# A change to a kernel

A Trainium2 kernel in Tile for eight cores. Each change is traced through the code before it is run; then its result is given, and at the end why.

## The inputs

From the reference program:

~~~python
D_MODEL = 1024
BATCH = 1
SEQ = 256
DEPTH = 2
CTX_LEN = 256
GRID_W = 64
N_HEADS = 8
Q_LORA = 384
KV_LORA = 256
QK_NOPE = 64
QK_ROPE = 32
V_DIM = 64
QK_DIM = QK_NOPE + QK_ROPE
ROPE_BASE = 10000.0
Q_BLOCK = 128
F_GROUPS = 4
F_GROUP_W = 128
F_WIDTH = F_GROUPS * F_GROUP_W
RNN_WIDTH = 512
RNN_HEADS = 8
RNN_BLOCK = RNN_WIDTH // RNN_HEADS
RNN_CONV = 4
LRU_C = 8.0
D_FF = 2816
FFN_CONV = 3
N_BRANCH = 3
N_MOD = 6
EPS = 1e-6
IN_SIZES = (Q_LORA, KV_LORA, QK_ROPE, F_WIDTH, RNN_WIDTH, RNN_WIDTH, N_BRANCH * D_MODEL)
D_IN = Q_LORA + KV_LORA + QK_ROPE + F_WIDTH + 2 * RNN_WIDTH + N_BRANCH * D_MODEL
kernel_name = 'hybrid_mla_fnet_rglru_prefix_dit'
~~~

The reference program's inputs, by name, type and shape, before any split over the cores:

~~~text
x: bfloat16 [1, 256, 1024]
c: bfloat16 [1, 1024]
ctx: bfloat16 [1, 256, 1024]
c_ctx: bfloat16 [1024]
w_ada: bfloat16 [2, 1024, 6144]
b_ada: bfloat16 [2, 6144]
norm_mix: bfloat16 [2, 1024]
norm_ffn: bfloat16 [2, 1024]
w_in: bfloat16 [2, 1024, 5280]
q_norm: bfloat16 [2, 384]
kv_norm: bfloat16 [2, 256]
w_uq: bfloat16 [2, 384, 8, 96]
w_ukv: bfloat16 [2, 256, 8, 128]
w_o_attn: bfloat16 [2, 512, 1024]
w_o_fourier: bfloat16 [2, 512, 1024]
rnn_conv_w: bfloat16 [2, 4, 512]
rnn_conv_b: bfloat16 [2, 512]
rg_w_a: bfloat16 [2, 2, 8, 64, 64]
rg_b_a: bfloat16 [2, 2, 512]
rg_w_x: bfloat16 [2, 2, 8, 64, 64]
rg_b_x: bfloat16 [2, 2, 512]
rg_lambda: bfloat16 [2, 2, 512]
w_o_rnn: bfloat16 [2, 512, 1024]
w_out: bfloat16 [2, 1024, 1024]
w_up: bfloat16 [2, 1024, 5632]
ffn_conv_w: bfloat16 [2, 3, 5632]
ffn_conv_b: bfloat16 [2, 5632]
w_down: bfloat16 [2, 2816, 1024]
final_norm: bfloat16 [1024]
~~~

## The kernel

This version passes the check below. Parts that the changes do not touch are left out, as marked.

~~~python
from contextlib import ExitStack
import numpy as np
import ml_dtypes
import concourse.bass as bass
import concourse.tile as tile
from concourse import mybir
AF = mybir.ActivationFunctionType
ALU = mybir.AluOpType
AX = mybir.AxisListType
F32 = mybir.dt.float32
BF = mybir.dt.bfloat16
I32 = mybir.dt.int32
HF = mybir.dt.float16
GROUPS = [list(range(8))]
ALL = ("core_a", "core_b", "hbm")
T = 256
EPS = 1e-6
MT = (128, 128, 96)
def input_shard_spec():
    return {
        "c": (None, ALL), "c_ctx": (ALL,), "w_ada": (None, ALL, None),
        "w_uq": (None, None, ALL, None), "w_ukv": (None, None, ALL, None),
        "w_o_attn": (None, None, ALL), "w_o_fourier": (None, None, ALL),
        "w_o_rnn": (None, None, ALL), "w_out": (None, None, ALL),
        "w_down": (None, ALL, None),
        "rg_w_a": (None, None, ALL, None, None), "rg_w_x": (None, None, ALL, None, None),
        "norm_ffn": (None, ALL), "rnn_conv_w": (None, None, ALL), "rnn_conv_b": (None, ALL),
        "rg_b_a": (None, None, ALL), "rg_b_x": (None, None, ALL), "rg_lambda": (None, None, ALL),
        "final_norm": (ALL,),
    }
VROWS = {}
# ... lines 32 to 39 left out
VFIN = _n
NV = _n + 1
# ... lines 42 to 61 left out
    st = np.zeros((128, 64)); st[np.arange(64), np.arange(64)] = 1; st[64 + np.arange(64), np.arange(64)] = 1
    tab = np.concatenate([np.eye(128), selk, rot, st, rc, rs, dl], 1)
    return tab.astype(np.float16), cs.astype(np.float16)
TAB_ID, TAB_SELK, TAB_ROT, TAB_ST, TAB_RC, TAB_RS, TAB_DL = 0, 128, 224, 256, 320, 576, 832
def kernel(tc, ins, outs):
    with ExitStack() as ctx:
        _Kernel(tc, ins, outs, ctx).run()
class _Kernel:
    def __init__(self, tc, ins, outs, ctx):
        self.tc, self.nc, self.ins, self.out = tc, tc.nc, ins, outs[0]
# ... lines 72 to 76 left out
        self.st = [{}, {}]
        self.nuid = 0
        self.inflight = []
        self.hold = None
        self.kvl = None
        self.window = 4
        self.tiny_loads = []
        self.dffn = {}
    def const(self, name, shape, dt=BF):
        return self.cp.tile(shape, dt, name=name)
    SHARED = {"prx": "mf", "pd": "lg", "sq": "ub", "zg": "lg", "xt0": "gyy", "xt1": "gya", "rv": "tr", "fa": "gt", "xsq": "lg", "fo0": "gyy", "fo1": "gya"}
    def act(self, name, s, shape, dt=HF):
        self.nuid += 1
        return self.ap.tile(shape, dt, name=f"{name}{s}_{self.nuid}", tag=f"{self.SHARED.get(name, name)}{s}")
    def tmp(self, name, shape, dt=HF):
        return self.wk.tile(shape, dt, name=name, tag=name)
    def ps(self, shape, dt=F32, pool=None):
        self.nuid += 1
        pool = pool or self.pm
        tag = "mm" if pool is self.pm else "at"
        return pool.tile(shape, dt, name=f"ps{self.nuid}", tag=tag)
    def mms(self, out, pairs):
        n = len(pairs)
        for i, (a, b) in enumerate(pairs):
            self.nc.tensor.matmul(out, a, b, start=(i == 0), stop=(i == n - 1))
    def exchange(self, sends, stream):
        with self.tc.collective(replica_groups=GROUPS, shared_outs=[d for d, *_ in sends], sems=len(sends), stream=stream) as cc:
            for i, (d, src, kind, pat, sizes) in enumerate(sends):
                inc = cc.remote_dma_broadcast_einops(d, src, remote_sem=cc.sems[i], sizes=sizes, **{kind: pat})
                cc.wait_inc(cc.sems[i], inc, acquire=[d])
    def load(self, name, shape, src, dt=BF, tag=None, throttle=False):
        t = self.cp.tile(shape, dt, name=name, tag=tag or name)
        self.dma(t[:], src, throttle)
        return t
    def dma(self, out, src, throttle=True):
        i = self.nc.sync.dma_start(out=out, in_=src)
        if self.hold is not None:
            self.tc.add_manual_dep(i.ins, self.hold.ins.name, mybir.DependencyInfo(mybir.DependencyClass.Sync, mybir.DependencyReason.DATA),
                                   reason="held behind an exchange")
            self.hold = None
        if throttle:
            q = self.inflight
            if len(q) >= self.window:
                self.tc.add_manual_dep(i.ins, q[-self.window].ins.name, mybir.DependencyInfo(mybir.DependencyClass.Sync, mybir.DependencyReason.DATA),
# ... lines 121 to 126 left out
        nc, ins = self.nc, self.ins
# ... lines 128 to 150 left out
    def load_rest(self):
        nc, ins = self.nc, self.ins
        pid = self.pid = nc.sync.partition_id()
        self.half = nc.sync.snap(pid % 2)
        self.grp = nc.sync.snap(pid // 2)
        self.win = {}
        self.load_win(0, (0,))
        self.load_win(0, (2,))
        self.load_small(0)
        self.dma(self.tab[:, 128:832], self.tsrc[:, 128:832])
    def load_rest2(self):
        nc, ins, pid = self.nc, self.ins, self.pid
        tsrc, bsrc = self.tsrc, self.bsrc
        self.hold = self.latop
        self.window = 2
        self.load_win(0, (1,))
        self.window = 7
        self.load_vecs2()
        for i in (3, 6, 9):
            self.tiny_loads.append(dict(out=self.badaD[:, i:i + 1, :], in_=bsrc[:, i:i + 1, :]))
        self.load_win(0, (3,))
        self.dma(self.tab[:, 832:], tsrc[:, 832:])
        cst = nc.inline_tensor(self.cst, name="dftw")
        self.cs = self.load("cs", [128, 128], cst[bass.ds(self.half, 1), :, :].rearrange("h p c -> (h p) c"), HF, throttle=True)
        self.load_win(0, (4, 5))
        self.load_ada(0, 1)
        self.load_big(0, "o")
        self.xo = self.const("xo", [128, 4, 128])
        for s, nm in ((1, "x"), (0, "ctx")):
            self.dma(self.xo[:, 2 * s:2 * s + 2, :], ins[nm][0].rearrange("(i p) d -> p i d", p=128)[:, :, bass.ds(pid * 128, 128)])
        self.window = 3
        self.load_ada(1, 0)
        self.load_ada(1, 1)
    def load_ffn(self, hold):
        self.hold = hold
        self.window = 2
        self.load_big(0, "up")
        self.load_small(1)
        self.load_down(0)
    def load_next(self, hold):
        self.window = 2
        self.hold = hold
        self.load_win(1, (0, 2, 1))
        self.load_win(1, (3, 4, 5))
        self.load_down(1)
        self.load_big(1, "o")
        self.load_big(1, "up")
    def load_ada(self, l, h):
        wa = self.ins["w_ada"]
        n = 4 if h else 2
        t = self.wada[l][h] = self.cp.tile([128, 1024 * n], BF, name=f"wada{l}{h}", tag="wadaA" if not h else "wadaC" if l else "wadaB")
        for j in range(n):
            self.dma(t[:, 1024 * j:1024 * j + 1024], wa[l, :, 2048 * h + 1024 * j:2048 * h + 1024 * j + 1024])
    def load_win(self, l, which):
        pid = self.pid
        w = self.ins["w_in"][l].rearrange("(p t) c -> p t c", t=8)
        d = self.win.setdefault(l, {})
        for m in which:
            d[m] = self.const(f"win{l}{m}", [128, 8, 128])
            for t in (slice(0, 4), slice(4, 8)):
                if m == 2:
                    self.dma(d[2][:, t, 0:64], w[:, t, bass.ds(pid * 64 + 1184, 64)])
                    self.dma(d[2][:, t, 64:128], w[:, t, bass.ds(pid * 64 + 1696, 64)])
                else:
                    off = pid * 128 if m == 0 else self.grp * 128 + 672 if m == 1 else pid * 128 + 2208 + 1024 * (m - 3)
                    self.dma(d[m][:, t, :], w[:, t, bass.ds(off, 128)])
    def load_vecs(self):
        nc, ins = self.nc, self.ins
        V = self.vrow = self.const("vrow", [NV1, 128])
        nc.vector.memset(V[:], 0.0)
        def put(key, src, c0=0, c1=128):
            b, n = VROWS[key]
            nc.gpsimd.dma_start(out=V[b:b + 2 * n, c0:c1], in_=src)
# ... lines 224 to 230 left out
    def load_vecs2(self):
        nc, ins, pid = self.nc, self.ins, self.pid
        V = self.vrow2 = self.const("vrow2", [NV - NV1, 128])
        def put(key, src):
            b, n = VROWS[key]
            self.tiny_loads.append(dict(out=V[b - NV1:b - NV1 + 2 * n, :], in_=src))
# ... lines 237 to 244 left out
    def load_small(self, l):
        ins = self.ins
        if l == 0:
            self.wuq, self.wukv, self.wga, self.wgx = {}, {}, {}, {}
        th = True
        self.wga[l] = self.load(f"wga{l}", [64, 2, 64], ins["rg_w_a"][l].rearrange("d h i j -> i (d h) j"), throttle=th)
        self.wgx[l] = self.load(f"wgx{l}", [64, 2, 64], ins["rg_w_x"][l].rearrange("d h i j -> i (d h) j"), throttle=th)
        self.wuq[l] = self.load(f"wuq{l}", [128, 3, 96], ins["w_uq"][l].rearrange("(t p) h e -> p t (h e)", p=128), throttle=th)
        self.wukv[l] = self.load(f"wukv{l}", [128, 2, 128], ins["w_ukv"][l].rearrange("(t p) h e -> p t (h e)", p=128), throttle=th)
    def load_big(self, l, part):
        ins, pid = self.ins, self.pid
        if l == 0 and part == "o":
            self.wo, self.wout, self.wup, self.wdn = {}, {}, {}, {}
        if part == "o":
            self.wo[l] = [self.load(f"wo{l}{i}", [128, 4, 128], ins[k][l].rearrange("(p q) c -> p q c", q=4), throttle=True)
                          for i, k in enumerate(("w_o_attn", "w_o_fourier", "w_o_rnn"))]
            self.wout[l] = self.load(f"wout{l}", [128, 8, 128], ins["w_out"][l].rearrange("(p t) c -> p t c", t=8), throttle=True)
        else:
            up = ins["w_up"][l].rearrange("(p t) c -> p t c", t=8)
            self.wup[l] = [self.const(f"wup{l}{h}", [128, 8, 352]) for h in range(2)]
            for h in (1, 0):
                for t in (0, 2, 4, 6):
                    self.dma(self.wup[l][h][:, t:t + 2, :], up[:, t:t + 2, bass.ds(pid * 352 + 2816 * h, 352)])
    def load_down(self, l):
        ins = self.ins
        self.wdn[l] = self.cp.tile([128, 3, 1024], BF, name=f"wdn{l}", tag="wadaB" if l else "wdn0")
        for t in range(2):
            self.dma(self.wdn[l][:, t, :], ins["w_down"][l, 128 * t:128 * t + 128, :])
        self.dma(self.wdn[l][0:96, 2, :], ins["w_down"][l, 256:352, :])
# ... lines 274 to 289 left out
    def table(self, f):
        self.nc.scalar.activation(self.warm[:], self.warm[:], f)
    def filler(self, n):
        ps = self.ps([128, 512])
        for _ in range(n):
            self.nc.tensor.matmul(ps[:], self.zero[:, 0:128], self.zero[:], start=True, stop=True)
    def rsqrt(self, parts, n, tag):
        nc = self.nc
        x = self.tmp(f"{tag}x", [128, n], F32)
        for lo, hi, src, sc in parts:
            nc.vector.tensor_scalar(out=x[:, lo:hi], in0=src, scalar1=sc, scalar2=EPS, op0=ALU.mult, op1=ALU.add)
        y = self.tmp(f"{tag}y", [128, n], F32)
        nc.gpsimd.tensor_tensor(out=y[:], in0=x[:], in1=self.mhalf[:, 0:n], op=ALU.pow)
        return y
    def diag2(self, cols, tag):
        d = self.tmp(tag, [128, 2, 128])
        for i in range(2):
            self.nc.vector.tensor_scalar(out=d[:, i, :], in0=self.ident, scalar1=cols[:, i:i + 1], scalar2=None, op0=ALU.mult)
        return d
    def vec(self, key, l, i=0, p0=0, p1=128):
        b, n = VROWS[key]
        k = b + l * n + i
        return self.vcol[p0:p1, k:k + 1]
# ... lines 313 to 326 left out
    def prep_vecs(self):
        nc = self.nc
        ps = self.ps([128, NV1], pool=self.pa)
        nc.tensor.matmul(ps[:], self.vrow[:], self.ident[0:NV1, 0:NV1], start=True, stop=True)
        self.vcol = self.const("vcol", [128, NV], F32)
        nc.vector.tensor_copy(self.vcol[:, 0:NV1], ps[:])
        b, _ = VROWS["ba"]
        self.hb = self.const("hb", [128, 4], F32)
        nc.vector.tensor_scalar(out=self.hb[:], in0=self.vcol[:, b:b + 4], scalar1=0.5, scalar2=None, op0=ALU.mult)
    def prep_vecs2(self):
        nc = self.nc
        n2 = NV - NV1
        pf = self.ps([128, 80], pool=self.pa)
        nc.tensor.matmul(pf[:, 48:48 + n2], self.vrow2[:], self.ident[0:n2, 0:n2], start=True, stop=True)
        nc.vector.tensor_copy(self.vcol[:, NV1:NV], pf[:, 48:48 + n2])
        self.fcol = self.const("fcol_", [128, 6, 8], F32)
        pv = pf[:, 0:48].rearrange("p (m s) -> p m s", s=8)
        for m in range(6):
            n = MT[m % 3]
            nc.tensor.matmul(pv[0:n, m, :], self.frow[:, m // 3, 128 * (m % 3):128 * (m % 3) + n], self.ident[0:8, 0:8], start=True, stop=True)
        for p, js in ((128, slice(0, 2)), (96, slice(2, 3))):
            v = lambda x: x[0:p].rearrange("p (h j) s -> p h j s", h=2)[:, :, js, :]
            nc.vector.tensor_copy(v(self.fcol), v(pv))
    def prep_layer(self, l):
        nc = self.nc
        if l == 0:
            self.dconv, self.wrot = {}, {}
        d = self.const(f"dconv{l}", [64, 4, 2, 64])
        st2 = self.tab[0:64, TAB_ID:TAB_ID + 64].unsqueeze(1).broadcast_to([64, 2, 64])
        for k in range(4):
            nc.vector.tensor_scalar(out=d[:, k, :, :], in0=st2, scalar1=self.vec("cw", l, k, 0, 64), scalar2=None, op0=ALU.mult)
        self.dconv[l] = d
    def prep_attn(self, l):
        nc = self.nc
        wq = self.const(f"wqf{l}", [128, 3, 96], HF)
        for t in range(3):
            nc.vector.tensor_scalar(out=wq[:, t, :], in0=self.wuq[l][:, t, :], scalar1=self.vec("qn", l, t),
                                    scalar2=None, op0=ALU.mult)
        r = self.wrot[l] = self.const(f"wrot{l}", [128, 3, 32], HF)
        nc.vector.tensor_scalar(out=r[:, :, 0:16], in0=wq[:, :, 80:96], scalar1=-1.0, scalar2=None, op0=ALU.mult)
        nc.vector.tensor_copy(r[:, :, 16:32], wq[:, :, 64:80])
        wk = self.const(f"wk{l}", [128, 2, 128], HF)
        for t in range(2):
            nc.vector.tensor_scalar(out=wk[:, t, :], in0=self.wukv[l][:, t, :], scalar1=self.vec("kvn", l, t), scalar2=None, op0=ALU.mult)
        self.wk_ = getattr(self, "wk_", {})
        self.wk_[l] = wk
        self.wqf = getattr(self, "wqf", {})
        self.wqf[l] = wq
    def prep_ffn(self, l):
        nc = self.nc
        d = self.dffn[l] = self.const(f"dffn{l}", [128, 4, 3, 128])
        for a, m in enumerate((3, 4, 5, 2)):
            n = MT[m % 3]
            for k in range(3):
                sc = self.fcol[0:n, m, 3 * l + k:3 * l + k + 1]
                if k == 0:
                    nc.scalar.activation(d[0:n, a, k, 0:n], self.ident[0:n, 0:n], AF.Copy, scale=sc)
                else:
                    nc.vector.tensor_scalar(out=d[0:n, a, k, 0:n], in0=self.ident[0:n, 0:n], scalar1=sc, scalar2=None, op0=ALU.mult)
            yield
    def silu_c(self):
        nc = self.nc
        t = self.const("csil_t", [128, 2], F32)
        nc.scalar.activation(t[:], self.csb[:], AF.Tanh, scale=0.5)
        nc.vector.scalar_tensor_tensor(out=t[:], in0=t[:], scalar=1.0, in1=self.csb[:], op0=ALU.add, op1=ALU.mult)
        self.csil = self.const("csil", [128, 2], HF)
        nc.vector.tensor_scalar(out=self.csil[:], in0=t[:], scalar1=0.5, scalar2=None, op0=ALU.mult)
        self.modD, self.modO, self.shD = {}, {}, {}
    def wada_cols(self, l, i, sl):
        t = self.wada[l][0 if i < 2 else 1]
        base = (i if i < 2 else i - 2) * 1024
        return t[:, base:base + 1024][:, sl]
    def ada(self, l, chD, chO, name, fine=False):
        nc = self.nc
        sends = []
# ... lines 402 to 430 left out
        if chD:
            r = self.const(f"rD{name}", [128, n * 16], F32)
            nc.vector.tensor_reduce(out=r[:], in_=gD[:].rearrange("p r f -> p f r"), axis=AX.X, op=ALU.add)
            for a, i in enumerate(chD):
                mD = self.const(f"mD{l}{i}", [128, 8, 2], F32)
# ... lines 436 to 444 left out
        if chO:
            r = self.const(f"rO{name}", [128, m * 2], F32)
            nc.vector.tensor_reduce(out=r[:], in_=gO[:].rearrange("p r f -> p f r"), axis=AX.X, op=ALU.add)
            for a, i in enumerate(chO):
                mO = self.const(f"mO{l}{i}", [128, 2], F32)
# ... lines 450 to 460 left out
    def ada_next(self):
        nc = self.nc
        l, chD, chO = 1, (0, 3), (1, 2, 4, 5)
        pO = self.ps([128, 8, 8])
        for a, i in enumerate(chO):
            for g in range(8):
                nc.tensor.matmul(pO[:, g, 2 * a:2 * a + 2], self.wada_cols(l, i, slice(128 * g, 128 * g + 128)), self.csil[:], start=True, stop=True)
            yield
        sO = self.const("sOc", [128, 8, 8], F32)
        nc.vector.tensor_copy(sO[:], pO[:])
        gO = self.const("gOc", [128, 8, 8], F32)
        pD = self.ps([128, 32])
        for a, i in enumerate(chD):
            for t in range(8):
                c = (a * 8 + t) * 2
                nc.tensor.matmul(pD[:, c:c + 2], self.wada_cols(l, i, slice(t, 1024, 8)), self.csil[:], start=True, stop=True)
            yield
        sD = self.const("sDc", [128, 32], F32)
        nc.vector.tensor_copy(sD[:], pD[:])
        gD = self.const("gDc", [128, 8, 32], F32)
        self.exchange([(gO[:], sO[:], "rearrange", "R p S f -> S p R f", None), (gD[:], sD[:], "repeat", "R p f -> S p R f", None)], "ada")
        yield
        b = VROWS["bada"][0] + 7
        ro = self.const("rOc", [128, 8], F32)
        nc.vector.tensor_reduce(out=ro[:], in_=gO[:].rearrange("p r f -> p f r"), axis=AX.X, op=ALU.add)
        mO = self.const("mOc", [128, 8], F32)
        v = lambda x: x[:].rearrange("p (a b s) -> p a b s", b=2, s=2)
        bias = self.vcol[:, b:b + 6].rearrange("p (a b) -> p a b", b=3)[:, :, 0:2].unsqueeze(3).broadcast_to([128, 2, 2, 2])
        nc.vector.tensor_tensor(out=v(mO), in0=v(ro), in1=bias, op=ALU.add)
        self.modO[l, 5] = mO[:, 6:8]
        for c, i, key in ((0, 1, "mix"), (4, 4, "ffn")):
            g = self.modO[l, i] = self.const(f"gs{l}{i}", [128, 2], F32)
            nc.vector.tensor_scalar(out=g[:], in0=mO[:, c:c + 2], scalar1=1.0, scalar2=self.vec(key, l), op0=ALU.add, op1=ALU.mult)
        h = self.modO[l, 2] = self.const("mO12h", [128, 2], F32)
        nc.vector.tensor_scalar(out=h[:], in0=mO[:, 2:4], scalar1=0.5, scalar2=None, op0=ALU.mult)
        yield
        rd = self.const("rDc", [128, 32], F32)
        nc.vector.tensor_reduce(out=rd[:], in_=gD[:].rearrange("p r f -> p f r"), axis=AX.X, op=ALU.add)
        sh = self.const("shc", [128, 2, 8, 2], HF)
        bd = self.badaD[:, 6:12, :].rearrange("p (a b) t -> p a b t", b=3)[:, :, 0, :].unsqueeze(3).broadcast_to([128, 2, 8, 2])
        nc.vector.tensor_tensor(out=sh[:], in0=rd[:].rearrange("p (a t s) -> p a t s", a=2, s=2), in1=bd, op=ALU.add)
        self.shD[l, 0], self.shD[l, 3] = sh[:, 0], sh[:, 1]
        yield
    def bias_rows(self, l, which, fine=False):
        nc = self.nc
        sh = self.shD[l, 0 if which == "mix" else 3]
        ps = self.ps([128, 6, 2], pool=self.pa)
        b = self.const(f"bias{l}{which}", [128, 6, 2], F32)
        for m in range(6):
            if which == "mix":
                n, w = 128, lambda t: self.win[l][m][:, t, :]
            else:
                n = MT[m % 3]
                w = lambda t: self.wup[l][m // 3][:, t, 128 * (m % 3):128 * (m % 3) + n]
            self.mms(ps[0:n, m, :], [(w(t), sh[:, t, :]) for t in range(8)])
            if fine:
                yield
        yield
        if which == "mix":
            nc.vector.tensor_copy(b[:], ps[:])
            self.bmix = b
            hb = self.const(f"bmixh{l}", [128, 3, 2], F32)
            nc.vector.tensor_scalar(out=hb[:], in0=b[:, 3:6, :], scalar1=0.5, scalar2=None, op0=ALU.mult)
            self.bmixh = hb
        else:
            nb = self.const(f"nb{l}", [128, 6, 2], HF)
            cb = self.const(f"cbt{l}", [128, 6, 2], F32)
            sw = self.const(f"sw{l}", [128, 6], F32)
            nc.vector.memset(nb[:], 0.0)
            for p, js in ((128, slice(0, 2)), (96, slice(2, 3))):
                v = lambda x: x[0:p].rearrange("p (h j) s -> p h j s", h=2)[:, :, js, :]
                fc = v(self.fcol)
                swv = sw[0:p].rearrange("p (h j) -> p h j", h=2)[:, :, js]
                nc.vector.tensor_reduce(out=swv, in_=fc[:, :, :, 3 * l:3 * l + 3], axis=AX.X, op=ALU.add)
                nc.vector.tensor_copy(v(b), v(ps))
                nc.vector.tensor_scalar(out=v(nb), in0=v(ps), scalar1=-1.0, scalar2=None, op0=ALU.mult)
                for k in range(2):
                    nc.vector.tensor_tensor(out=v(cb)[:, :, :, k], in0=v(b)[:, :, :, k], in1=swv, op=ALU.mult)
                    nc.vector.tensor_tensor(out=v(cb)[:, :, :, k], in0=v(cb)[:, :, :, k], in1=fc[:, :, :, 6 + l], op=ALU.add)
            self.nb, self.cbt = getattr(self, "nb", {}), getattr(self, "cbt", {})
            self.nb[l], self.cbt[l] = nb, cb
        yield
    def x_stats(self):
        nc = self.nc
        ss = [self.const(f"ss{s}", [128, 2], F32) for s in range(2)]
        for s in range(2):
            j = self.act("xsq", s, [128, 2, 1024], BF)
            for i in range(2):
                if s == 0:
                    sqi = nc.scalar.activation(j[:, i, :], self.xt[s, i][:], AF.Square, accum_out=ss[s][:, i:i + 1])
                    if i == 0:
                        self.hold = sqi
                else:
                    nc.vector.tensor_tensor_reduce(out=j[:, i, :], in0=self.xt[s, i][:], in1=self.xt[s, i][:], scale=1.0, scalar=0.0,
# ... lines 555 to 557 left out
        for s in range(2):
            self.st[s]["dx"] = self.diag2(rs[s], "dx")
    def x_own(self, s):
        nc = self.nc
        po = self.ps([128, 2, 128])
        for i in range(2):
            nc.tensor.matmul(po[:, i, :], self.xo[:, 2 * s + i, :], self.ident, start=True, stop=True)
        xr = self.act("xres", s, [128, T], F32)
        nc.vector.tensor_copy(xr[:], po[:].rearrange("p i t -> p (i t)"))
        self.st[s]["xr"] = xr
# ... lines 568 to 590 left out
    def proj(self, l, s, m, n=128):
        ps = self.ps([128, T])
        zf = self.st[s]["zf"]
        self.mms(ps[0:n, :], [(self.win[l][m][:, t, 0:n], zf[:, t, :]) for t in range(8)])
        if l == 0:
            return ps
        r = self.tmp("rsp", [128, T], F32)
        self.nc.vector.tensor_tensor(out=r[0:n, :], in0=ps[0:n, :], in1=self.st[s]["rs"][0:n, :], op=ALU.mult)
        return r
    def with_bias(self, l, s, m, out, src, p0=0, p1=128):
        if l == 0:
            return self.nc.scalar.copy(out, src)
        return self.nc.scalar.activation(out, src, AF.Identity, bias=self.bmix[p0:p1, m, s:s + 1])
    def latents(self, l, s):
        ps = self.ps([128, T])
        zf = self.st[s]["zf"]
        self.mms(ps[:], [(self.win[l][0][:, t, :], zf[:, t, :]) for t in range(8)])
        lat = self.act("lat", s, [128, T])
        if l:
            self.recv_b(s)
            n = 128 if s else 64
            rp = self.st[s]["rp"] = self.ps([128, T])
            self.mms(rp[0:n, :], [(self.win[l][2][:, t, 0:n], zf[:, t, :]) for t in range(8)])
            r = self.tmp("rsp", [128, T], F32)
            self.nc.vector.tensor_tensor(out=r[:], in0=ps[:], in1=self.st[s]["rs"][:], op=ALU.mult)
            ps = r
        self.latop = self.with_bias(l, s, 0, lat[:], ps[:])
        lg = self.act("lg", s, [128, 8, T])
        self.exchange([(lg[:], lat[:], "repeat", "R p f -> S p R f", None)], f"s{s}")
        self.st[s]["lg"] = lg
    def fourier(self, l, s):
        nc = self.nc
        src = self.proj(l, s, 1)
        yield
        uf = self.act("uf", s, [128, T])
        self.with_bias(l, s, 1, uf[:], src[:])
        yield
        pz = self.ps([128, 2, 128], pool=self.pa)
        for i in range(2):
            nc.tensor.matmul(pz[:, i, :], uf[:, 128 * i:128 * i + 128], self.cs[:], start=True, stop=True)
        yield
        z = self.act("fz", s, [128, 2, 128])
        nc.scalar.copy(z[:], pz[:])
        yield
        py = self.ps([64, T], pool=self.pa)
        self.mms(py[:], [(z[:, i, 64 * k:64 * k + 64], self.tab[:, TAB_DL + (2 * i + k) * T:TAB_DL + (2 * i + k + 1) * T])
                         for i in range(2) for k in range(2)])
        yield
        nc.scalar.copy(self.pair(s)[:, 1, :], py[:])
        self.send_pair(s)
        yield
    def pair(self, s):
        st = self.st[s]
        if st.get("yy") is None:
            st["yy"], st["yn"] = self.act("yy", s, [64, 2, T]), 0
        st["yn"] += 1
        return st["yy"]
    def send_pair(self, s):
        st = self.st[s]
        if st["yn"] < 2:
            return
        g = self.act("gyy", s, [128, 4, 2, T])
        self.exchange([(g[:], st["yy"][:], "repeat", "R (p q) i f -> S (R p) q i f", {"p": 16, "q": 4})], f"s{s}")
        yg = st.setdefault("yg", {})
        yg[2], yg[1] = g[:, :, 0, :], g[:, :, 1, :]
        st["yy"] = None
    def send_y(self, s, i, k):
        g = self.act(f"g{k}", s, [128, 4, T])
        self.exchange([(g[:], self.st[s][k][:], "repeat", "R (p q) f -> S (R p) q f", {"p": 16, "q": 4})], f"s{s}")
        self.st[s].setdefault("yg", {})[i] = g
    def rnn(self, l, s, full=True):
        nc = self.nc
        st = self.st[s]
        if l:
            src = self.scaled(l, s, st["rp"], 128 if full else 64)
        else:
            src = self.proj(l, s, 2, 128 if full else 64)
        yield
        u2 = self.act("u2", s, [64, T + 3])
        nc.gpsimd.memset(u2[:, 0:2], 0.0)
        nc.gpsimd.memset(u2[:, T + 2:T + 3], 0.0)
        self.with_bias(l, s, 2, u2[:, 2:T + 2], src[0:64, :], 0, 64)
        if full:
            gu = st["gu"] = self.act("gu", s, [128, T])
            if l == 0:
                nc.scalar.activation(gu[64:128, :], src[64:128, :], AF.Gelu_apprx_tanh)
            else:
                nc.scalar.activation(gu[64:128, :], src[64:128, :], AF.Gelu_apprx_tanh, bias=self.bmix[64:128, 2, s:s + 1])
        yield
        pc = self.ps([128, T], pool=self.pa)
        self.mms(pc[:], [(self.dconv[l][:, k, :, :].rearrange("p h c -> p (h c)"), u2[:, k:k + T]) for k in range(4)])
        yield
        u = self.act("uc", s, [128, T])
        nc.vector.tensor_scalar(out=u[:], in0=pc[:], scalar1=self.vec("cb", l), scalar2=None, op0=ALU.add)
        yield
        pr = self.ps([128, T], pool=self.pa)
        nc.tensor.matmul(pr[:], self.wga[l][:].rearrange("p d j -> p (d j)"), u[0:64, :], start=True, stop=True)
        px = self.ps([128, T], pool=self.pa)
        nc.tensor.matmul(px[:], self.wgx[l][:].rearrange("p d j -> p (d j)"), u[0:64, :], start=True, stop=True)
        yield
        tr = self.act("tr", s, [128, T], F32)
        nc.scalar.activation(tr[:], pr[:], AF.Tanh, scale=0.5, bias=self.hb[:, l:l + 1])
        ti = self.tmp("ti", [128, T])
        nc.scalar.activation(ti[:], px[:], AF.Tanh, scale=0.5, bias=self.hb[:, 2 + l:3 + l])
        th = self.act("th", s, [128, T], F32)
        nc.scalar.activation(th[:], tr[:], AF.Tanh, scale=self.hcn[:, l:l + 1], bias=self.hcn[:, l:l + 1])
        a = self.act("ra", s, [128, T], F32)
        nc.scalar.activation(a[:], tr[:], AF.Exp, scale=self.hc[:, l:l + 1], bias=self.hc[:, l:l + 1])
        v = self.act("rv", s, [128, T], F32)
        nc.scalar.activation(v[:], a[:], AF.Square)
        yield
        b1 = self.act("rb", s, [128, T], F32)
        nc.vector.scalar_tensor_tensor(out=b1[:], in0=ti[:], scalar=1.0, in1=u[:], op0=ALU.add, op1=ALU.mult)
        yield
        nc.vector.scalar_tensor_tensor(out=v[:], in0=v[:], scalar=1.0, in1=th[:], op0=ALU.add, op1=ALU.mult)
        st.update(a=a, v=v, b1=b1)
        yield
    def rnn_scan(self, l, s, full=True):
        nc = self.nc
        st = self.st[s]
# ... lines 711 to 718 left out
            i0, i1 = self.h0[0:64, 0:1], self.h0[64:128, 0:1]
        nc.vector.tensor_tensor_scan(out=h[0:64, :], data0=a[0:64, :], data1=bt[0:64, :], initial=i0, op0=ALU.mult, op1=ALU.add)
        if s == 0:
            nc.gpsimd.tensor_copy(self.h0[0:64, :], h[0:64, T - 1:T])
        yield
        nc.vector.tensor_tensor_scan(out=h[64:128, ::-1], data0=a[64:128, ::-1], data1=bt[64:128, ::-1], initial=i1,
                                     op0=ALU.mult, op1=ALU.add)
        if s == 0:
            nc.gpsimd.tensor_copy(self.h0[64:128, :], h[64:128, 0:1])
        yield
        if full:
            ph = self.ps([64, T], pool=self.pm)
            nc.tensor.matmul(ph[:], self.tab[:, TAB_ST:TAB_ST + 64], h[:], start=True, stop=True)
            yield
            nc.vector.tensor_tensor(out=self.pair(s)[:, 0, :], in0=ph[:], in1=st["gu"][64:128, :], op=ALU.mult)
            self.send_pair(s)
            yield
    def gates(self, l, s):
        nc = self.nc
        g = self.act("gt", s, [128, 3, T])
        self.st[s]["gt"] = g
        zf = self.st[s]["zf"]
        for i in range(3):
            ps = self.ps([128, T])
            for t in range(8):
                nc.tensor.matmul(ps[:], self.win[l][3 + i][:, t, :], zf[:, t, :], start=(t == 0), stop=(t == 7))
                if t == 3:
                    yield
            src = self.scaled(l, s, ps)
            yield
            if l == 0:
                nc.scalar.activation(g[:, i, :], src[:], AF.Tanh, scale=0.5)
            else:
                nc.scalar.activation(g[:, i, :], src[:], AF.Tanh, scale=0.5, bias=self.bmixh[:, i, s:s + 1])
    def scaled(self, l, s, ps, n=128):
        if l == 0:
            return ps
        r = self.tmp("rsp", [128, T], F32)
        self.nc.vector.tensor_tensor(out=r[0:n, :], in0=ps[0:n, :], in1=self.st[s]["rs"][0:n, :], op=ALU.mult)
        return r
    def qkv(self, l, s, with_q=True):
        nc = self.nc
        st = self.st[s]
        lg = st["lg"]
        if self.kvl != l:
            self.kvl = l
            self.nuid += 1
            self.K = self.ap.tile([96, 2 * T], HF, name=f"Kb{self.nuid}", tag="Kb")
            self.V = self.ap.tile([128, 4, 64], HF, name=f"Vb{self.nuid}", tag="Vb")
        K = self.K[:, s * T:s * T + T]
# ... lines 769 to 829 left out
        yield
    def attend(self, l, s, i):
        nc = self.nc
        st = self.st[s]
        nk = 4 if s else 2
        if i == 0:
            st["pyt"] = self.ps([64, T], pool=self.pm)
        pyt = st["pyt"]
        p = self.ps([128, nk * 128], pool=self.pa)
        nc.tensor.matmul(p[:], st["q"][:, 128 * i:128 * i + 128], self.K[:, 0:nk * 128], start=True, stop=True)
        yield
        mx = self.tmp("mx", [128, 1], F32)
        nc.vector.reduce_max(mx[:], p[:], axis=AX.X)
        nc.vector.tensor_scalar(out=mx[:], in0=mx[:], scalar1=-1.0, scalar2=st["qsc"][:, i:i + 1], op0=ALU.mult, op1=ALU.mult)
        yield
        pr = self.tmp("pr", [128, nk * 128])
        sm = self.tmp("sm", [128, 1], F32)
        nc.scalar.activation(pr[:], p[:], AF.Exp, scale=st["qsc"][:, i:i + 1], bias=mx[:], accum_out=sm[:])
        yield
        nc.vector.reciprocal(sm[:], sm[:])
        dg = self.tmp("dg", [128, 128])
        nc.vector.tensor_scalar(out=dg[:], in0=self.ident, scalar1=sm[:], scalar2=None, op0=ALU.mult)
        yield
        pt = self.ps([128, nk, 128], pool=self.pa)
        for k in range(nk):
            nc.tensor.matmul(pt[:, k, :], pr[:, 128 * k:128 * k + 128], dg[:], start=True, stop=True)
        yield
        pts = self.tmp("pts", [128, nk, 128])
        if i or l or s == 0:
            nc.scalar.copy(pts[:], pt[:])
        else:
            nc.vector.tensor_copy(pts[:], pt[:])
        yield
        self.mms(pyt[:, 128 * i:128 * i + 128], [(self.V[:, k, :], pts[:, k, :]) for k in range(nk)])
        yield
        if i == 1:
            ya = self.act("ya", s, [64, T])
            self.yop = nc.vector.tensor_copy(ya[:], pyt[:])
            st["ya"] = ya
            self.send_y(s, 0, "ya")
    def merge_a(self, l, s, i):
        nc = self.nc
        st = self.st[s]
        ps = self.ps([128, T], pool=self.pa)
        self.mms(ps[:], [(self.wo[l][i][:, q, :], st["yg"][i][:, q, :]) for q in range(4)])
        m = self.tmp(f"mg{i}", [128, T])
        nc.vector.scalar_tensor_tensor(out=m[:], in0=st["gt"][:, i, :], scalar=1.0, in1=ps[:], op0=ALU.add, op1=ALU.mult)
        mp = st.setdefault("mp", [])
        mp.append(m)
        if len(mp) == 2:
            nc.vector.tensor_tensor(out=mp[0][:], in0=mp[0][:], in1=m[:], op=ALU.add)
    def merge_ab(self, l, s, i):
        self.merge_a(l, s, i)
        self.merge_b(l, s)
        yield
    def merge_b(self, l, s):
        nc = self.nc
        st = self.st[s]
        m = self.act("mgd", s, [128, T])
        nc.vector.tensor_tensor(out=m[:], in0=st["mp"][0][:], in1=st["mp"][2][:], op=ALU.add)
        mf = self.act("mf", s, [128, 8, T])
        self.exchange([(mf[:], m[:], "repeat", "R (p t) f -> S (R p) t f", {"p": 16, "t": 8})], f"s{s}")
        st["mf"] = mf
        st["mp"] = []
    def merge_c(self, l, s):
        ps = self.ps([128, T])
        self.mms(ps[:], [(self.wout[l][:, t, :], self.st[s]["mf"][:, t, :]) for t in range(8)])
        self.residual(l, s, ps, self.modO[l, 2])
    def residual(self, l, s, ps, gate):
        xr = self.st[s]["xr"]
        self.nc.vector.scalar_tensor_tensor(out=xr[:], in0=ps[:], scalar=gate[:, s:s + 1], in1=xr[:], op0=ALU.mult, op1=ALU.add)
    def send_z(self, l, s, gs, ffn=True):
        nc = self.nc
        st = self.st[s]
        xr = st["xr"]
        z = self.act("z", s, [128, T])
        cg = self.act("cg", s, [128, 8, 2], F32)
        zf = self.act("zf", s, [128, 8, T])
        sq = self.tmp("zsq", [128, T], BF)
        nc.scalar.activation(sq[:], xr[:], AF.Square)
        self.zop = nc.vector.tensor_scalar(out=z[:], in0=xr[:], scalar1=gs[:, s:s + 1], scalar2=None, op0=ALU.mult)
        st.update(zf=zf, cg=cg)
        sends = [lambda: self.exchange([(zf[:], z[:], "repeat", "R (p t) f -> S (R p) t f", {"p": 16, "t": 8})], f"s{s}")]
        if ffn:
            sends.pop()()
        yield
        col = self.sumsq(s, sq)
        self.exchange([(cg[:], col[:], "repeat", "R p f -> S p R f", None)], f"s{s}c")
        for f in sends:
            f()
        yield
    def recv_a(self, s):
        y = self.rms_cols(self.st[s]["cg"])
        yield
        self.st[s]["dz"] = self.diag2(y, "dz")
        yield
    def recv_b(self, s):
        nc = self.nc
        d = self.st[s]["dz"]
        pss = self.ps([128, T], pool=self.pa)
        for i in range(2):
            nc.tensor.matmul(pss[:, 128 * i:128 * i + 128], self.onesh[:], d[:, i, :], start=True, stop=True)
        rs = self.act("rs", s, [128, T], F32)
        nc.scalar.copy(rs[:], pss[:])
        self.st[s]["rs"] = rs
    def sumsq(self, s, sq):
        nc = self.nc
        pc = self.ps([128, 2])
        for i in range(2):
            nc.tensor.matmul(pc[:, i:i + 1], sq[:, 128 * i:128 * i + 128], self.ones[:, 0:1], start=True, stop=True)
        col = self.act("col", s, [128, 2], F32)
        nc.vector.tensor_copy(col[:], pc[:])
        return col
    def rms_cols(self, cg):
        ssum = self.tmp("ssum", [128, 2], F32)
        self.nc.vector.tensor_reduce(out=ssum[:], in_=cg[:].rearrange("p r i -> p i r"), axis=AX.X, op=ALU.add)
        return self.rsqrt([(0, 2, ssum[:], 1.0 / 1024)], 2, "nz")
    def ffn_pads(self, l, s):
        ub = self.st[s]["ub"] = self.act("ub", s, [128, 6, T + 2])
        for c in (0, T + 1):
            self.nc.gpsimd.tensor_copy(ub[:, :, c:c + 1], self.nb[l][:, :, s:s + 1])
    def ffn(self, l, s):
        nc = self.nc
        st = self.st[s]
        ub = st["ub"]
        act = self.act("fa", s, [128, 3, T], BF)
        gls, cvs = {}, {}
        order = [(0, 0), (0, 1), (1, 0), (1, 1), (2, 1), (2, 0)]
        pss = {}
        def proj(i):
            j, h = order[i]
            n = MT[j]
            pss[i] = self.ps([128, T])
            self.mms(pss[i][0:n, :], [(self.wup[l][h][:, t, 128 * j:128 * j + n], st["zf"][:, t, :]) for t in range(8)])
        def evac(i):
            j, h = order[i]
            n, m = MT[j], 3 * h + j
            self.evop = nc.vector.tensor_tensor(out=ub[0:n, m, 1:T + 1], in0=pss[i][0:n, :], in1=st["rs"][0:n, :], op=ALU.mult)
        def conv(i, pool=None):
            j, h = order[i]
            n, m = MT[j], 3 * h + j
            pc = self.ps([128, T], pool=pool or self.pa)
            a = j if h else 3
            self.mms(pc[0:n, :], [(self.dffn[l][0:n, a, k, 0:n], ub[0:n, m, k:k + T]) for k in range(3)])
            cb = self.cbt[l][0:n, m, s:s + 1]
            if h:
                gl = gls[j] = self.tmp("gl", [128, T])
                nc.scalar.activation(gl[0:n, :], pc[0:n, :], AF.Gelu_apprx_tanh, bias=cb)
            else:
                nc.vector.scalar_tensor_tensor(out=act[0:n, j, :], in0=pc[0:n, :], scalar=cb, in1=gls[j][0:n, :], op0=ALU.add, op1=ALU.mult)
        def aconv(i):
            j, h = order[i]
            cv = cvs[j] = self.tmp("cv", [128, T])
            nc.scalar.activation(cv[:], ub[:, j, 1:T + 1], AF.Identity, scale=self.fcol[:, j, 3 * l + 1:3 * l + 2],
                                 bias=self.cbt[l][:, j, s:s + 1])
        def vconv(i):
            j, h = order[i]
            cv = cvs[j]
            for k in (0, 2):
                nc.vector.scalar_tensor_tensor(out=cv[:], in0=ub[:, j, k:k + T], scalar=self.fcol[:, j, 3 * l + k:3 * l + k + 1], in1=cv[:],
                                               op0=ALU.mult, op1=ALU.add)
        def prod(j):
            nc.vector.tensor_tensor(out=act[:, j, :], in0=cvs[j][:], in1=gls[j][:], op=ALU.mult)
# ... lines 993 to 1023 left out
        def mm(g, k, j):
            c = 128 * (2 * g + k)
            nc.tensor.matmul(pds[g][:, k, :], self.wdn[l][0:MT[j], j, c:c + 128], act[0:MT[j], j, :], start=(j == 0), stop=(j == 2))
        for g in range(4):
            mm(g, 0, 0)
            if g == 1:
                conv(5, self.pm)
        for g in range(4):
            mm(g, 0, 1)
        for g in range(4):
            mm(g, 0, 2)
            for j in range(3):
                mm(g, 1, j)
            if g == 2:
                yield
            if g % 2:
                nc.scalar.copy(pd[:, 2 * g:2 * g + 2, :], pds[g][:])
            else:
                nc.vector.tensor_copy(pd[:, 2 * g:2 * g + 2, :], pds[g][:])
        pr = self.act("prx", s, [128, 8, T], BF)
        self.exchange([(pr[:], pd[:], "rearrange", "R p S f -> S p R f", None)], f"s{s}")
        st["prx"] = pr
        yield
    def ffn_sum(self, l, s):
        ps = self.ps([128, T])
        self.mms(ps[:], [(self.ident, self.st[s]["prx"][:, r, :]) for r in range(8)])
        self.residual(l, s, ps, self.modO[l, 5])
    def final(self):
        nc = self.nc
        xr = self.st[1]["xr"]
        z = self.act("z", 1, [128, T])
        nc.vector.tensor_scalar(out=z[:], in0=xr[:], scalar1=self.vcol[:, VFIN:VFIN + 1], scalar2=None, op0=ALU.mult)
        sq = self.tmp("zsq", [128, T], BF)
        nc.scalar.activation(sq[:], xr[:], AF.Square)
        col = self.sumsq(1, sq)
        pt = self.ps([128, 2, 128], HF)
        for i in range(2):
            nc.tensor.transpose(pt[:, i, :], z[:, 128 * i:128 * i + 128], self.ident)
        zt = self.const("fzt", [128, 2, 128], HF)
        nc.vector.tensor_copy(zt[:], pt[:])
        cg = self.const("fcg", [128, 8, 2], F32)
        zg = self.act("zg", 1, [128, 2, 8, 128])
        self.exchange([(cg[:], col[:], "repeat", "R p f -> S p R f", None),
                       (zg[:], zt[:], "repeat", "R p i f -> S p i R f", None)], "s1")
        rs = self.rms_cols(cg)
        for i in range(2):
            o = self.act(f"fo{i}", 1, [128, 1024], BF)
# ... lines 1071 to 1075 left out
    def run(self):
        self.load_start()
        self.consts()
        E = mybir.EngineType
        with self.tc.manual_schedule(engines={E.Activation, E.PE, E.DVE, E.Pool}):
            self.body()
    @staticmethod
    def rr(*gens):
        live = list(gens)
        while live:
            for g in list(live):
                try:
                    next(g)
                except StopIteration:
                    live.remove(g)
    @staticmethod
    def seq(order, **gens):
        for k in order.split():
            next(gens[k], None)
        for g in gens.values():
            for _ in g:
                pass
    @staticmethod
    def after(n, g):
        for _ in range(n):
            yield
        yield from g
    def rnn_sqrt(self):
        for s in range(2):
            v = self.st[s]["v"]
            self.nc.scalar.activation(v[:], v[:], AF.Sqrt, scale=0.25, bias=self.tiny[:])
    def do(self, f, *a):
        f(*a)
        yield
    def body(self):
        rr, after, do = self.rr, self.after, self.do
        self.silu_c()
        self.prep_lam()
        self.table(AF.Gelu_apprx_tanh)
        ga = self.ada(0, [0, 1], [], "a")
        next(ga)
        gx = self.x_stats()
        next(gx)
        self.load_rest()
        self.filler(8)
        rr(ga)
        rr(gx)
        rr(self.mod0(0))
        self.latents(0, 0)
        rr(self.mod0(1))
        self.latents(0, 1)
        self.load_rest2()
        self.prep_vecs()
        self.prep_layer(0)
        self.prep_attn(0)
        seq = self.seq
        a, b = self.rnn(0, 0), self.rnn(0, 1)
        seq("A B A B C A A C C B A C B D A C D B D C D A B D D", A=self.first(a, 7), B=self.first(b, 6), C=self.qkv(0, 0), D=self.qkv(0, 1))
        seq("E F E F E F A B B S I E F I E F I E F E F F G G G H J H H J G I J H G J I H J",
            A=a, B=b, E=self.attend(0, 1, 0), F=self.attend(0, 1, 1), G=self.rnn_scan(0, 0), H=self.rnn_scan(0, 1),
            I=self.fourier(0, 1), J=self.gates(0, 1), S=do(self.rnn_sqrt))
        self.load_ffn(self.yop)
        gb = self.ada(0, [3], [2, 4, 5], "b")
        next(gb)
        self.prep_vecs2()
        k, j = self.attend(0, 0, 0), self.gates(0, 0)
        q, f, p = self.attend(0, 0, 1), self.fourier(0, 0), self.prep_ffn(0)
        br = self.late(lambda: self.bias_rows(0, "ffn", True))
        seq("K L X M N O I J J J K L B B K L K L K L I K L P P I", K=self.first(k, 6), L=self.first(q, 6), M=do(self.merge_a, 0, 1, 0), N=do(self.merge_a, 0, 1, 1),
            O=self.merge_ab(0, 1, 2), X=do(self.x_own, 1), I=self.first(f, 4), J=self.first(j, 3), B=gb, P=self.first(p, 2))
        self.merge_c(0, 1)
        for _ in range(4):
            next(br)
        z1 = self.send_z(0, 1, self.modO[0, 4])
        next(z1)
        self.table(AF.Gelu_apprx_tanh)
        rr(z1)
        next(k)
        next(q)
        next(f)
        rr(br)
        self.x_own(0)
        self.ffn_pads(0, 1)
        self.ffn_pads(0, 0)
        rr(j)
        ra = self.recv_a(1)
        next(ra)
        rr(q)
        rr(f)
        rr(k)
        f1 = self.ffn(0, 1)
        next(f1)
        rr(ra)
        next(f1)
        self.load_next(self.evop)
        next(f1)
        next(p)
        next(f1)
        rr(p)
        self.merge_a(0, 0, 0)
        self.merge_a(0, 0, 2)
        next(f1)
        rr(self.merge_ab(0, 0, 1))
        z0 = self.send_z(0, 0, self.modO[0, 4])
        next(f1)
        self.prep_layer(1)
        next(f1)
        self.merge_c(0, 0)
        next(z0)
        self.prep_attn(1)
        next(f1)
        rr(z0)
        rr(f1)
        gc = self.ada_next()
        for _ in range(7):
            next(gc)
        f0 = self.ffn(0, 0)
        next(f0)
        rr(self.recv_a(0))
        bm = self.bias_rows(1, "mix", True)
        zz = self.late(lambda: self.send_z(1, 1, self.modO[1, 1], False))
        seq("F S F F G Z F Z G F B B B F B B B R F F R", F=f0, G=gc, S=do(self.ffn_sum, 0, 1), Z=zz, B=bm, R=self.late(lambda: self.recv_a(1)))
        self.latents(1, 1)
        b, d = self.rnn(1, 1), self.qkv(1, 1)
        next(b)
        next(b)
        rr(self.prep_ffn(1))
        self.ffn_sum(0, 0)
        z0 = self.send_z(1, 0, self.modO[1, 1], False)
        next(z0)
        self.table(AF.Exp)
        next(b)
        rr(z0)
        f, g = self.fourier(1, 1), self.gates(1, 1)
        seq("B D R B I B I B J R J I D B", B=self.first(b, 5), D=self.first(d, 2), R=self.recv_a(0), I=self.first(f, 3), J=self.first(g, 2))
        self.latents(1, 0)
        a, c = self.rnn(1, 0, False), self.qkv(1, 0, False)
        sc, sx = self.rnn_scan(1, 0, False), self.rnn_scan(1, 1)
        seq("A A D A I D A A D I A C D C A C A T C S C T2 I G H",
            A=a, C=c, D=d, I=f, G=self.first(sc, 1), H=self.first(sx, 1), S=do(self.rnn_sqrt), T=do(self.table, AF.Sqrt), T2=do(self.table, AF.Exp))
        seq("E F E F E F G E F E F G H J E F H J E F F J H H J", E=self.attend(1, 1, 0), F=self.attend(1, 1, 1), J=g, G=sc, H=sx)
        rr(self.bias_rows(1, "ffn"))
        self.ffn_pads(1, 1)
        for i in (0, 1, 2):
            self.merge_a(1, 1, i)
        self.merge_b(1, 1)
        self.filler(6)
        self.merge_c(1, 1)
        z1 = self.send_z(1, 1, self.modO[1, 4])
        next(z1)
        self.table(AF.Gelu_apprx_tanh)
        rr(z1)
        self.filler(8)
        rr(self.recv_a(1))
        rr(self.ffn(1, 1))
        self.filler(6)
        self.ffn_sum(1, 1)
        self.final()
    @staticmethod
    def first(g, n):
        for _ in range(n):
            yield next(g, None)
    @staticmethod
    def late(make):
        yield from make()
~~~

## The check

Each version is built for the chip and then run in the instruction-level simulator with its race detector on. The run must end, and the outputs must be finite and agree with the reference within bounds. A version can fail by a data race, a semaphore race, a deadlock, NaN or inf, wrong values, a read of memory that it has not written, or a refusal by the build. The simulator fills memory that was never written with NaN and refuses most reads of bytes that still belong to an earlier tile. Tile gives a tile its slot at its first write; tiles of one tag take their slots in the order in which the code first writes them, while other ready work may be reordered; a deadlock over slots is found when the kernel is built.

## Change 1, to the kernel above

~~~diff
--- before.py
+++ after.py
@@ -187,14 +187,18 @@
         self.load_big(0, "up")
         self.load_small(1)
         self.load_down(0)
-    def load_next(self, hold):
+    def load_next(self):
+        self.window = 8
+        for which in ((0,), (2,), (1, 3), (4,)):
+            self.hold = yield
+            self.load_win(1, which)
+        self.hold = yield
         self.window = 2
-        self.hold = hold
-        self.load_win(1, (0, 2, 1))
-        self.load_win(1, (3, 4, 5))
+        self.load_win(1, (5,))
         self.load_down(1)
         self.load_big(1, "o")
         self.load_big(1, "up")
+        yield
     def load_ada(self, l, h):
         wa = self.ins["w_ada"]
         n = 4 if h else 2
@@ -478,6 +482,7 @@
         sD = self.const("sDc", [128, 32], F32)
         nc.vector.tensor_copy(sD[:], pD[:])
         gD = self.const("gDc", [128, 8, 32], F32)
+        yield
         self.exchange([(gO[:], sO[:], "rearrange", "R p S f -> S p R f", None), (gD[:], sD[:], "repeat", "R p f -> S p R f", None)], "ada")
         yield
         b = VROWS["bada"][0] + 7
@@ -733,7 +738,7 @@
             nc.vector.tensor_tensor(out=self.pair(s)[:, 0, :], in0=ph[:], in1=st["gu"][64:128, :], op=ALU.mult)
             self.send_pair(s)
             yield
-    def gates(self, l, s):
+    def gates(self, l, s, split=False):
         nc = self.nc
         g = self.act("gt", s, [128, 3, T])
         self.st[s]["gt"] = g
@@ -748,6 +753,8 @@
             yield
             if l == 0:
                 nc.scalar.activation(g[:, i, :], src[:], AF.Tanh, scale=0.5)
+                if split:
+                    yield
             else:
                 nc.scalar.activation(g[:, i, :], src[:], AF.Tanh, scale=0.5, bias=self.bmixh[:, i, s:s + 1])
     def scaled(self, l, s, ps, n=128):
@@ -886,7 +893,7 @@
         nc = self.nc
         st = self.st[s]
         m = self.act("mgd", s, [128, T])
-        nc.vector.tensor_tensor(out=m[:], in0=st["mp"][0][:], in1=st["mp"][2][:], op=ALU.add)
+        self.mop = nc.vector.tensor_tensor(out=m[:], in0=st["mp"][0][:], in1=st["mp"][2][:], op=ALU.add)
         mf = self.act("mf", s, [128, 8, T])
         self.exchange([(mf[:], m[:], "repeat", "R (p t) f -> S (R p) t f", {"p": 16, "t": 8})], f"s{s}")
         st["mf"] = mf
@@ -942,7 +949,7 @@
         return col
     def rms_cols(self, cg):
         ssum = self.tmp("ssum", [128, 2], F32)
-        self.nc.vector.tensor_reduce(out=ssum[:], in_=cg[:].rearrange("p r i -> p i r"), axis=AX.X, op=ALU.add)
+        self.ssop = self.nc.vector.tensor_reduce(out=ssum[:], in_=cg[:].rearrange("p r i -> p i r"), axis=AX.X, op=ALU.add)
         return self.rsqrt([(0, 2, ssum[:], 1.0 / 1024)], 2, "nz")
     def ffn_pads(self, l, s):
         ub = self.st[s]["ub"] = self.act("ub", s, [128, 6, T + 2])
@@ -1040,6 +1047,7 @@
                 nc.scalar.copy(pd[:, 2 * g:2 * g + 2, :], pds[g][:])
             else:
                 nc.vector.tensor_copy(pd[:, 2 * g:2 * g + 2, :], pds[g][:])
+        yield
         pr = self.act("prx", s, [128, 8, T], BF)
         self.exchange([(pr[:], pd[:], "rearrange", "R p S f -> S p R f", None)], f"s{s}")
         st["prx"] = pr
@@ -1104,6 +1112,9 @@
         for s in range(2):
             v = self.st[s]["v"]
             self.nc.scalar.activation(v[:], v[:], AF.Sqrt, scale=0.25, bias=self.tiny[:])
+    def loads(self, g):
+        g.send(self.zop)
+        yield
     def do(self, f, *a):
         f(*a)
         yield
@@ -1138,11 +1149,11 @@
         gb = self.ada(0, [3], [2, 4, 5], "b")
         next(gb)
         self.prep_vecs2()
-        k, j = self.attend(0, 0, 0), self.gates(0, 0)
+        k, j = self.attend(0, 0, 0), self.gates(0, 0, True)
         q, f, p = self.attend(0, 0, 1), self.fourier(0, 0), self.prep_ffn(0)
         br = self.late(lambda: self.bias_rows(0, "ffn", True))
-        seq("K L X M N O I J J J K L B B K L K L K L I K L P P I", K=self.first(k, 6), L=self.first(q, 6), M=do(self.merge_a, 0, 1, 0), N=do(self.merge_a, 0, 1, 1),
-            O=self.merge_ab(0, 1, 2), X=do(self.x_own, 1), I=self.first(f, 4), J=self.first(j, 3), B=gb, P=self.first(p, 2))
+        seq("K L X M N O I J J J J K L B B K L K L K L I K L P P I", K=self.first(k, 6), L=self.first(q, 6), M=do(self.merge_a, 0, 1, 0), N=do(self.merge_a, 0, 1, 1),
+            O=self.merge_ab(0, 1, 2), X=do(self.x_own, 1), I=self.first(f, 4), J=self.first(j, 4), B=gb, P=self.first(p, 2))
         self.merge_c(0, 1)
         for _ in range(4):
             next(br)
@@ -1154,20 +1165,24 @@
         next(q)
         next(f)
         rr(br)
+        next(j)
+        next(j)
         self.x_own(0)
         self.ffn_pads(0, 1)
         self.ffn_pads(0, 0)
-        rr(j)
         ra = self.recv_a(1)
         next(ra)
         rr(q)
         rr(f)
         rr(k)
+        ld = self.load_next()
+        next(ld)
         f1 = self.ffn(0, 1)
         next(f1)
         rr(ra)
         next(f1)
-        self.load_next(self.evop)
+        ld.send(self.evop)
+        rr(j)
         next(f1)
         next(p)
         next(f1)
@@ -1176,25 +1191,32 @@
         self.merge_a(0, 0, 2)
         next(f1)
         rr(self.merge_ab(0, 0, 1))
+        ld.send(self.mop)
         z0 = self.send_z(0, 0, self.modO[0, 4])
         next(f1)
         self.prep_layer(1)
         next(f1)
-        self.merge_c(0, 0)
-        next(z0)
-        self.prep_attn(1)
-        next(f1)
-        rr(z0)
-        rr(f1)
         gc = self.ada_next()
         for _ in range(7):
             next(gc)
+        self.merge_c(0, 0)
+        next(z0)
+        ld.send(self.zop)
+        next(f1)
+        rr(z0)
+        next(f1)
+        ra = self.recv_a(0)
+        next(ra)
+        rr(f1)
+        next(gc)
+        ld.send(self.ssop)
         f0 = self.ffn(0, 0)
         next(f0)
-        rr(self.recv_a(0))
+        rr(ra)
+        self.prep_attn(1)
         bm = self.bias_rows(1, "mix", True)
         zz = self.late(lambda: self.send_z(1, 1, self.modO[1, 1], False))
-        seq("F S F F G Z F Z G F B B B F B B B R F F R", F=f0, G=gc, S=do(self.ffn_sum, 0, 1), Z=zz, B=bm, R=self.late(lambda: self.recv_a(1)))
+        seq("F S F F G Z L F Z G F B B B F B B B R F F R", F=f0, G=gc, S=do(self.ffn_sum, 0, 1), Z=zz, B=bm, R=self.late(lambda: self.recv_a(1)), L=self.late(lambda: self.loads(ld)))
         self.latents(1, 1)
         b, d = self.rnn(1, 1), self.qkv(1, 1)
         next(b)
~~~

### Trace

1. Hunks in order.
   - `load_next` becomes a generator: five `self.hold = yield` stops, window 8 then 2, same tiles `win10`..`win15`, `wdn1`, `wo1*`, `wout1`, `wup1*`.
   - `ada_next` gains a yield before its "ada" exchange.
   - `gates` gains `split` yields (layer 0 only).
   - `merge_b` records `mop`, and `rms_cols` records `ssop`.
   - `ffn` gains a yield between the `pd` copies and the `prx` exchange.
   - `loads(g)` sends `self.zop`.
   - `body` reorders the gates remainder, `ada_next`, `merge_c(0, 0)`, `recv_a(0)` and `prep_attn(1)`.
   - No new tile, shape or operand appears.

2. Does the `load_next` protocol run out or receive None? `next(ld)` sets the window to 8 and stops at the first `self.hold = yield`.
   - `send(evop)` loads tile 0, `send(mop)` loads 2, `send(zop)` loads 1 and 3, `send(ssop)` loads 4.
   - After the fourth send the loop ends and stops at the fifth `self.hold = yield`.
   - `loads` sends `zop`: window 2, tile 5, down, "o", "up", then the closing `yield`. No StopIteration escapes.
   - `send` returns at the trailing yield, and `loads` itself then yields. `seq` drains it once, with no second send.

3. Is each held instruction emitted before it is sent?
   - `evop` comes from `evac` in f1. The old code read it at the same point, after the second `next(f1)`.
   - `mop` is set by `rr(self.merge_ab(0, 0, 1))`, on the line before its send.
   - `zop` is set by `next(z0)` just before its send.
   - `ssop` is set by `next(ra)`, because `recv_a` begins with `y = self.rms_cols(...)`.
   - The last `zop` is from the first Z, and the string has `Z L`.
   - Every edge therefore points backward in program order. The rest of `dma` is partly left out; the printed guard `len(q) >= self.window` protects `q[-8]`.

4. Are the layer-1 weights named and loaded before use? The first reader of `self.win[1]` is `bias_rows(1, "mix")`, at the first B. The string order is `... G Z L F Z G F B`, so L has run `load_win(1, (5,))` by then, and the DMA writes precede the reads in traced order. PE's m=5 matmul waits on a DMA held by `zop`. `zop` needs `xr` (S) and `modO[1, 1]` (first G), both earlier than B. No cycle through SP.

5. `wdn1` uses tag `wadaB`, whose earlier tile is `wada01`. Its readers belong to `gb`, drained by the first `seq` in which B=gb stands. The load has moved later, so that release is still earlier. `wup1` and `wo1` have their own tags and are read only in `bias_rows(1, "ffn")` and layer 1's merges and FFN.

6. `ada_next` count: four yields in the pO loop, two in the pD loop, and the new one after `gD` make seven. Seven `next(gc)` calls now stop before the exchange, and the eighth, after `rr(f1)`, emits it. The two G's then give `mO`/`gs` and `shD`, as before: `modO[1, 1]` exists when the late Z is made, and `shD[1, 0]` exists before B.

7. Gates count: with split, each i yields at t==3, after `scaled` and after the Tanh. `J=self.first(j, 4)` stops in the middle of i=1's accumulation, the old stop. Two `next(j)` finish i=1 and its Tanh, freeing that PSUM tile before `x_own(0)` asks for one. `rr(j)` does i=2. `merge_a(0, 0, 0)`, `(0, 0, 2)` and `merge_ab(0, 0, 1)` come after, so all of `gt` is written. `zf` was captured at generator start, and `send_z(0, 0)` writes the next `zf0` tile only later. The `fa`/`gt0` sharing is met only in f0, after the merges.

8. Can i=2's PSUM tile block PE for ever inside f1? It is emitted after f1's second stop. Tiles then held are `pss` entries. Their evacuation needs `rs`; since `evop` already exists, `st["rs"]` was produced earlier. The i=2 tile is freed by a Tanh on ScalarE depending only on PE, and `rr(j)` adds nothing to VectorE. The printed string `F S F` also takes one "mm" tile (`ffn_sum`) after f0's second stop, so the same generator leaves a slot there. Bank counts and f's middle are left out, so this is not counted in slots.

9. Can `ada_next` block at f1's seventh stop? `pO` (256 bytes per partition) and `pD` (128) are written, then copied out by VectorE at once, then `merge_c` takes one. They are not all needed at the same time: each is released by the copy that follows it. The danger would be unfinished "mm" tiles, whose completion is behind pO on PE. The first printed `pds` write is `mm(g, 0, 0)`. The nine F's of f0 place the `if g == 2` stop at the eighth, so the seventh stop lies before that printed block or within left-out lines ahead of it. The old code put `merge_c`'s "mm" tile at this stop too. PSUM groups in `pO` and `pD` are single matmuls with start and stop, so clearing bits hurts no partial sum: the Trainium skill's PSUM page says `first_mm` clears bits, not data.

10. The eighth `next(f1)` stops at g==2, and `rr(z0)` follows as before. The ninth reaches the new yield with `pd` copied. `next(ra)` emits a VectorE reduce of `cg` and the Pool power; the `cg` exchange was emitted by `rr(z0)`. Does putting these before the `prx` exchange make a cross-core cycle? Each core's `cg` send depends on `sumsq`, earlier on every core, so the reduce completes without `prx`. The exchanges keep the order z, cg, prx, ada on all cores.

11. `nzy` lives from `next(ra)` to `rr(ra)`; printed f0 code between uses no `nz` tag, and `dz` is written at the old place. `recv_b` for stream 0 still follows `rr(ra)`. `prep_attn(1)` now follows it; its weights `wuq1`/`wukv1` come from `load_ffn`, and its readers are in `qkv(1, 1)` and `qkv(1, 0, False)`.

12. The new yield in `ffn` elsewhere: f0's ninth F stops before the exchange, then R runs, then `seq` drains F first and sets `st["prx"]`. `ffn_sum(0, 0)` comes well after. `pr` takes tag `mf0`, last read by `merge_c(0, 0)`. `rr(self.ffn(1, 1))` just runs through.

13. Weighing: no ordering, naming or value change breaks in the printed code. The riskiest new accesses are the PSUM tiles of `ada_next` and gate 2 taken while f1 is open. They are closed by `nc.vector.tensor_copy(sO[:], pO[:])`, its `sD` twin and the gate's Tanh, each needing nothing emitted later. The remaining doubt is a slot deadlock through left-out lines. The version is expected to pass.

Verdict before the run: it passes the check (chance of passing: 88 in 100).

### Result

The version passed the check.

## Why change 1 passed

A near version deadlocked:

~~~text
concourse.bass_interp.DeadlockException: Deadlock detected!
Tile ps133_1109 (needed by I-1110, InstMatmult from kernel.py::101) is waiting for a slot of tag 'mm' of pool 'pmm' (bufs=3); all of that tag's slots are held by ps109_886, ps131_1091, ps132_1100.
If the tiles on a line above must be live at the same time, raise bufs= for their tag or give some of them another tag.
Core 0, ins I-1111, InstMatmult from kernel.py::101 deadlocked waiting for instruction I-1110, InstMatmult from kernel.py::101 to start in instruction I-1111
Core 0, ins I-1112, InstMatmult from kernel.py::101 deadlocked waiting for instruction I-1111, InstMatmult from kernel.py::101 to start in instruction I-1112
[cut]
~~~

From that version to this one:

~~~diff
--- before.py
+++ after.py
@@ -739,5 +739,5 @@
             self.send_pair(s)
             yield
-    def gates(self, l, s):
+    def gates(self, l, s, split=False):
         nc = self.nc
         g = self.act("gt", s, [128, 3, T])
@@ -754,4 +754,6 @@
             if l == 0:
                 nc.scalar.activation(g[:, i, :], src[:], AF.Tanh, scale=0.5)
+                if split:
+                    yield
             else:
                 nc.scalar.activation(g[:, i, :], src[:], AF.Tanh, scale=0.5, bias=self.bmixh[:, i, s:s + 1])
@@ -1148,9 +1150,9 @@
         next(gb)
         self.prep_vecs2()
-        k, j = self.attend(0, 0, 0), self.gates(0, 0)
+        k, j = self.attend(0, 0, 0), self.gates(0, 0, True)
         q, f, p = self.attend(0, 0, 1), self.fourier(0, 0), self.prep_ffn(0)
         br = self.late(lambda: self.bias_rows(0, "ffn", True))
-        seq("K L X M N O I J J J K L B B K L K L K L I K L P P I", K=self.first(k, 6), L=self.first(q, 6), M=do(self.merge_a, 0, 1, 0), N=do(self.merge_a, 0, 1, 1),
-            O=self.merge_ab(0, 1, 2), X=do(self.x_own, 1), I=self.first(f, 4), J=self.first(j, 3), B=gb, P=self.first(p, 2))
+        seq("K L X M N O I J J J J K L B B K L K L K L I K L P P I", K=self.first(k, 6), L=self.first(q, 6), M=do(self.merge_a, 0, 1, 0), N=do(self.merge_a, 0, 1, 1),
+            O=self.merge_ab(0, 1, 2), X=do(self.x_own, 1), I=self.first(f, 4), J=self.first(j, 4), B=gb, P=self.first(p, 2))
         self.merge_c(0, 1)
         for _ in range(4):
@@ -1164,4 +1166,6 @@
         next(f)
         rr(br)
+        next(j)
+        next(j)
         self.x_own(0)
         self.ffn_pads(0, 1)
~~~

The tightest place is the "mm" tag, which the near version's message gives three slots. Stream 0's gate generator stops after four matmuls of gate 1, in both versions (`J J J` unsplit, `J J J J` split), so that PSUM tile is held half accumulated.

The near version left it open until `rr(j)`, which this change moves behind `ld.send(self.evop)` and so behind the first two stops of `f1`. There ps133_1109, needed by I-1110, finds ps109_886, ps131_1091 and ps132_1100 in all three slots. Counting on from gate 1's tile, the printed `ps` and `act` calls raise `nuid` by 22 up to the first projection of `f1`, if the left-out later steps of `ada` raise it by none. That makes ps109_886 gate 1's tile and ps131_1091 and ps132_1100 `f1` projections; the suffixes 1091, 1100 and 1109 stand nine apart, which fits eight matmuls to a projection. I-1111 and I-1112 stand behind I-1110, and the matmuls that finish gate 1 would come later still on PE.

The added pair `next(j)` / `next(j)` runs gate 1's last four matmuls and its Tanh before `x_own(0)`, so the slot is free for `f1`. The yield under `if split:` is needed: without it the second `next(j)` would open gate 2's tile and stop at `t == 3`. In the kernel before the change, `rr(j)` stood ahead of `recv_a(1)` and `f1`.

The rule is that a tag's slot stays held until its tile's last access, because Tile makes a tile's release depend on all of its accesses. The message shows only the consequence: a tile waits while three others hold all the slots of its tag.

On a chip. No chip run of this version is shown, and a pass in the simulator leaves that open.

The trace in hindsight. The forecast was right. Step 7 decided it: "Two `next(j)` finish i=1 and its Tanh, freeing that PSUM tile". It names `x_own(0)` as the beneficiary and does not reach `f1`'s projections, where the near version stopped; step 13 ranks gate 2 and `pO` as the risk, not gate 1.

The counts in steps 2, 6 and 7 and the 256 and 128 bytes recount correctly.

Steps 9, 10 and 12 place the `if g == 2` stop at the eighth `next` and the new yield at the ninth. The string has eight F's, and only with the `next(f0)` before it are there nine, so "nine F's" in step 9 and "ninth F" in step 12 count that call too. The yields in `ffn`'s left-out lines are not printed, so the placement is a guess. Step 8 also leans on those lines. The pass settles the slot doubts of steps 8 and 9 for this version.

To carry over. When a change moves the rest of a half-run generator behind other PE work, list the PSUM tile it holds open at its stop and count that tag's slots up to the line that now finishes it.
